# A change to a kernel

A Trainium2 kernel in Tile for eight cores. Each change is traced through the code before it is run; then its result is given, and at the end why.

## The inputs

From the reference program:

~~~python
D_MODEL = 1024
BATCH = 1
SEQ = 256
DEPTH = 2
N_EVEN = (DEPTH + 1) // 2
N_ODD = DEPTH // 2
POOL_WINDOWS = (2, 4, 8, 16)
POOL_GROUPS = len(POOL_WINDOWS)
POOL_GROUP_DIM = D_MODEL // POOL_GROUPS
SSM_EXPAND = 2
SSM_D_INNER = SSM_EXPAND * D_MODEL
SSM_HEAD_DIM = 64
SSM_N_HEADS = SSM_D_INNER // SSM_HEAD_DIM
SSM_N_GROUPS = 8
SSM_HEADS_PER_GROUP = SSM_N_HEADS // SSM_N_GROUPS
SSM_D_STATE = 128
SSM_CONV = 4
SSM_CHUNK = 128
SSM_BC_DIM = SSM_N_GROUPS * SSM_D_STATE
SSM_CONV_DIM = SSM_D_INNER + 2 * SSM_BC_DIM
SSM_IN_DIM = SSM_D_INNER + SSM_CONV_DIM + SSM_N_HEADS
D_FF_DENSE = 2816
N_EXPERTS = 8
TOP_K = 2
D_FF_EXPERT = 3584
NORM_EPS = 1e-6
SSM_NORM_EPS = 1e-5
DT_MIN = 1e-3
DT_MAX = 1e-1
kernel_name = "hybrid_pool_ssd_moe_trunk"
_drawn_inputs = setup_float32
def setup_float32(seed: int = 0) -> dict:
    key = jax.random.key(0)
    ks = jax.random.split(key, 32)
    f32 = jnp.float32
    def nrm(k, shape, fan_in):
        return jax.random.normal(k, shape, f32) * (fan_in ** -0.5)
    def gain(k, shape):
        return 1.0 + 0.1 * jax.random.normal(k, shape, f32)
    dt0 = jnp.exp(jax.random.uniform(ks[14], (N_ODD, SSM_N_HEADS), f32)
                  * (np.log(DT_MAX) - np.log(DT_MIN)) + np.log(DT_MIN))
    dt_bias = dt0 + jnp.log(-jnp.expm1(-dt0))
    return {
        "x": jax.random.normal(ks[0], (BATCH, SEQ, D_MODEL), f32),
        "pool_norm_w": gain(ks[1], (N_EVEN, D_MODEL)),
        "pool_w": nrm(ks[2], (N_EVEN, POOL_GROUPS, POOL_GROUP_DIM, POOL_GROUP_DIM), POOL_GROUP_DIM),
        "pool_scale": 0.5 + 0.05 * jax.random.normal(ks[3], (N_EVEN, D_MODEL), f32),
        "dense_norm_w": gain(ks[4], (N_EVEN, D_MODEL)),
        "dense_w_gate": nrm(ks[5], (N_EVEN, D_MODEL, D_FF_DENSE), D_MODEL),
        "dense_w_up": nrm(ks[6], (N_EVEN, D_MODEL, D_FF_DENSE), D_MODEL),
        "dense_w_down": nrm(ks[7], (N_EVEN, D_FF_DENSE, D_MODEL), D_FF_DENSE),
        "ssd_norm_w": gain(ks[8], (N_ODD, D_MODEL)),
        "ssd_w_in": nrm(ks[9], (N_ODD, D_MODEL, SSM_IN_DIM), D_MODEL),
        "ssd_conv_w": 0.5 * jax.random.normal(ks[10], (N_ODD, SSM_CONV, SSM_CONV_DIM), f32),
        "ssd_conv_b": 0.02 * jax.random.normal(ks[11], (N_ODD, SSM_CONV_DIM), f32),
        "ssd_dt_bias": dt_bias,
        "ssd_a_log": jnp.log(jax.random.uniform(ks[12], (N_ODD, SSM_N_HEADS), f32, 1.0, 16.0)),
        "ssd_d": gain(ks[13], (N_ODD, SSM_N_HEADS)),
        "ssd_gate_norm_w": gain(ks[15], (N_ODD, SSM_D_INNER)),
        "ssd_w_out": nrm(ks[16], (N_ODD, SSM_D_INNER, D_MODEL), SSM_D_INNER),
        "moe_norm_w": gain(ks[17], (N_ODD, D_MODEL)),
        "moe_w_router": nrm(ks[18], (N_ODD, D_MODEL, N_EXPERTS), D_MODEL),
        "moe_w_gate": nrm(ks[19], (N_ODD, N_EXPERTS, D_MODEL, D_FF_EXPERT), D_MODEL),
        "moe_w_up": nrm(ks[20], (N_ODD, N_EXPERTS, D_MODEL, D_FF_EXPERT), D_MODEL),
        "moe_w_down": nrm(ks[21], (N_ODD, N_EXPERTS, D_FF_EXPERT, D_MODEL), D_FF_EXPERT),
        "final_norm_w": gain(ks[22], (D_MODEL,)),
    }
def setup_float32(seed=0):
    import zlib
    import numpy as np
    out = dict(_drawn_inputs(seed))
    spreads = {}
    factors = {}
    for name, (base, spread) in spreads.items():
        noise = np.random.default_rng([zlib.crc32(name.encode()), seed]).standard_normal(out[name].shape)
        drawn = base * np.exp(spread * noise) if base else spread * noise
        out[name] = __import__('jax').numpy.asarray(drawn.astype(out[name].dtype))
    for name, factor in factors.items():
        out[name] = (out[name] * factor).astype(out[name].dtype)
    return out
def setup_inputs():
    return {k: jnp.asarray(v).astype(jnp.bfloat16) for k, v in setup_float32(0).items()}
~~~

## The kernel

This version passes the check below. Parts that the changes do not touch are left out, as marked.

~~~python
from concourse import mybir
import concourse.bass as bass
BF = mybir.dt.bfloat16
F32 = mybir.dt.float32
FH = mybir.dt.float16
I32 = mybir.dt.int32
U32 = mybir.dt.uint32
ALU = mybir.AluOpType
ACTF = mybir.ActivationFunctionType
ET = mybir.EngineType
A8 = ("core_a", "core_b", "hbm")
D = 1024
NK = 8
# ... lines 14 to 16 left out
CH = 2
# ... lines 18 to 36 left out
def kernel(tc, ins, outs):
    nc = tc.nc
    pid_sp = nc.sync.partition_id()
    pid_dve = nc.vector.partition_id()
    with tc.manual_schedule(engines={ET.PE, ET.Activation, ET.DVE, ET.Pool, ET.SP}):
        body(tc, ins, outs, pid_sp, pid_dve)
def body(tc, ins, outs, pid_sp, pid_dve):
    nc = tc.nc
    out = outs[0]
    PE, ACT, DVE, POOL, SP = nc.tensor, nc.scalar, nc.vector, nc.gpsimd, nc.sync
    x = ins["x"]
    G = [list(range(8))]
    def after(inst, *befores):
        for b in befores:
            tc.add_manual_dep(inst.ins, b.ins.name, mybir.DependencyInfo(mybir.DependencyClass.Sync, mybir.DependencyReason.DATA),
                              reason="bulk load behind the exchange")
    with (
        tc.sbuf_pool(name="const", bufs=1) as cst,
# ... lines 55 to 64 stand in the diff
        identf = cst.tile([128, 128], F32, name="identf")
        dmat = cst.tile([128, 256], BF, name="dmat")
        mask = cst.tile([128, 256], BF, name="mask")
        uinc = cst.tile([128, 256], BF, name="uinc")
        ustr = cst.tile([128, 128], BF, name="ustr")
        ones = cst.tile([128, 128], BF, name="ones")
        maskn = cst.tile([128, 128], BF, name="maskn")
        sel = cst.tile([128, 64], BF, name="sel")
        sel1 = cst.tile([128, 64], BF, name="sel1")
        sel16 = cst.tile([128, 16], BF, name="sel16")
        iota = cst.tile([128, 256], BF, name="iota")
        mhalf = cst.tile([128, 2], F32, name="mhalf")
        vecs = cst.tile([128, NK, 4], F32, name="vecs")
        cwc = cst.tile([128, 4, 5], F32, name="cwc")
        gwc = cst.tile([128, 2], F32, name="gwc")
# ... lines 80 to 99 stand in the diff
        wtiles = []
        issued = [0]
        LF = NCH - 2
        seq = [(c, i, slice(0, D)) for c in range(LF) for i in range(3)]
        seq += [(c, i, None) for c in (LF, LF + 1) for i in range(2)]
        seq += [(c, 2, slice(h * 512, (h + 1) * 512)) for h in range(2) for c in (LF, LF + 1)]
        def bulk(n, gate=()):
            for _ in range(n):
                if issued[0] >= len(seq):
                    return
                c, i, cols = seq[issued[0]]
                if c >= len(wtiles):
                    pool = pools[1] if WA <= c < WA + WB else pools[0]
                    wtiles.append((pool.tile([128, NK, CH * 128], BF, tag="mg", name=f"mg{c}"),
                                   pool.tile([128, NK, CH * 128], BF, tag="mu", name=f"mu{c}"),
                                   pool.tile([128, CH, D], BF, tag="md", name=f"md{c}")))
                if i < 2:
                    dst, src = wtiles[c][i][:], (mg, mu)[i][:, :, c * CH * 128:(c + 1) * CH * 128]
                else:
                    dst, src = wtiles[c][2][:, :, cols], md[:, c * CH:(c + 1) * CH, cols]
                dm = SP.dma_start(out=dst, in_=src)
                after(dm, *gate)
                gate = ()
                issued[0] += 1
# ... lines 124 to 127 left out
        ):
            def pst(shape, name):
                return ps.tile(shape, F32, tag="p", bufs=7, name=name)
            def psmall(shape, name):
                return ps.tile(shape, F32, tag="s", bufs=1, name=name)
# ... lines 133 to 160 left out
            xown = p1.tile([32, D], BF, name="xown")
# ... lines 162 to 169 left out
            SP.dma_start(out=wi[:, :, 0:256], in_=win[:, :, bass.ds(pid_sp * 256, 256)])
            cwr = p1.tile([5, 512], BF, name="cwr")
            for src, dst in ((ins["ssd_conv_w"][0], cwr[0:4, :]), (ins["ssd_conv_b"], cwr[4:5, :])):
                SP.dma_start(out=dst[:, 0:256], in_=src[:, bass.ds(pid_sp * 256, 256)])
                SP.dma_start(out=dst[:, 256:384], in_=src[:, bass.ds(pid_sp * 128 + 2048, 128)])
                SP.dma_start(out=dst[:, 384:512], in_=src[:, bass.ds(pid_sp * 128 + 3072, 128)])
            SP.dma_start(out=wo[:], in_=ins["ssd_w_out"][0].rearrange("(c p) d -> p c d", p=128))
            bulk(2)
            ioti = p1.tile([128, 256], I32, tag="io", name="ioti")
            POOL.iota(ioti[:], pattern=[[1, 256]], base=0, channel_multiplier=-1)
            iotj = p1.tile([128, 256], I32, name="iotj")
            POOL.iota(iotj[:], pattern=[[1, 256]], base=0, channel_multiplier=0)
# ... lines 182 to 198 stand in the diff
            DVE.tensor_scalar(mask[:], dmat[:], 0.0, None, ALU.is_ge)
            full = p1.tile([128, 4, 256], BF, name="full")
            for g, w in enumerate(WINS):
                DVE.tensor_scalar(full[:, g, :], dmat[:], float(w), 1.0 / w, ALU.is_lt, ALU.mult)
            DVE.tensor_tensor(full[:], full[:], mask[:].unsqueeze(1).broadcast_to([128, 4, 256]), ALU.mult)
            DVE.tensor_copy(iota[:], iotj[:])
            cnt16 = p1.tile([128, 4, 16], F32, name="cnt16")
            for g, w in enumerate(WINS):
                DVE.tensor_scalar(cnt16[:, g, :], iota[:, 0:16], 1.0, float(w), ALU.add, ALU.min)
            DVE.reciprocal(cnt16[:], cnt16[:])
            fx = p1.tile([128, 4, 16], F32, name="fx")
# ... lines 210 to 220 left out
            for t in range(2):
                ACT.activation(sq1[:].rearrange("p k f -> p (k f)")[:, t * D:(t + 1) * D], xt[:, t, :], ACTF.Square,
                               accum_out=ss0[:, t:t + 1])
# ... lines 224 to 241 left out
            pscp = [pst([128, 512], f"pscp{i}") for i in range(2)]
            psc = p1.tile([128, D], BF, tag="t2", name="psc")
            for i in range(2):
                PE.matmul(pscp[i][:], lhsT=ones[0:1, :], rhs=psr[:, i * 512:(i + 1) * 512], start=True, stop=True)
                ACT.copy(psc[:, i * 512:(i + 1) * 512], pscp[i][:])
            columns(0)
            DVE.tensor_scalar(vecs[:, :, 1], vecs[:, :, 1], 0.0625, None, ALU.mult)
            vrow[1] = p1.tile([2, D], BF, tag="vr", name="vrow1")
            for i, n in enumerate(("ssd_norm_w", "moe_norm_w")):
                POOL.dma_start(out=vrow[1][i:i + 1, :], in_=ins[n][0:1, :])
            POOL.dma_start(out=gwr[:], in_=ins["ssd_gate_norm_w"][0].rearrange("(c p) -> c p", p=128))
            POOL.dma_start(out=dtb[:], in_=ins["ssd_dt_bias"][0:1, :].broadcast_to([128, 4]))
# ... lines 254 to 260 stand in the diff
            h1T = p1.tile([128, NK, 256], FH, name="h1T")
            def pws_(g):
                for c in range(2):
                    DVE.tensor_tensor(pws[:, 2 * g + c, :], pw[:, 2 * g + c, :], psc[:, g * 256:(g + 1) * 256], ALU.mult)
            def pool_a(g):
                pp = pst([128, 2, 256], f"pp{g}")
# ... lines 267 to 307 left out
            pTown = p1.tile([128, NK, 2, 16], FH, name="pTown")
            DVE.tensor_copy(pTown[:], pT[:].rearrange("p k (t i) -> p k t i", t=2)[:, :, :, bass.ds(pid_dve * 16, 16)])
            s1 = psmall([128, 2], "s1")
            ms1 = p1.tile([128, 2], F32, name="ms1")
            rs1 = p1.tile([128, 2], F32, name="rs1")
            rs1s = p1.tile([128, 2], F32, name="rs1s")
            hT = p1.tile([128, 3, 256], FH, name="hT")
            rs1row = p1.tile([128, 256], F32, tag="z1", name="rs1row")
            gus = []
            DVE.tensor_copy(identf[:], identb[:])
            sgf = p1.tile([128, 16], F32, name="sgf")
            DVE.reduce_sum(sgf[:], identb[:].rearrange("q (r i) -> q i r", r=8), mybir.AxisListType.X)
            DVE.tensor_copy(sel16[:], sgf[:])
            DVE.memset(sel[:], 0.0)
# ... lines 322 to 327 stand in the diff
            DVE.tensor_scalar(maskn[:], mask[:, 0:128], 30000.0, -30000.0, ALU.mult, ALU.add)
            for f, (f0, fn) in enumerate(FT):
                gu = pst([128, 2, 256], f"gu{f}")
                gus.append(gu)
# ... lines 332 to 334 left out
                if f == 0:
                    for t in range(2):
                        for k in range(NK):
                            PE.matmul(s1[:, t:t + 1], lhsT=sq1[:, k, t * 128:(t + 1) * 128], rhs=ones[:, 0:1],
# ... lines 339 to 372 left out
            for t in range(2):
                for dh in range(2):
                    pos_[t, dh] = pst([128, 512], f"po{t}{dh}")
            for f, (f0, fn) in enumerate(FT):
                for t in range(2):
                    for dh in range(2):
                        PE.matmul(pos_[t, dh][:], lhsT=hT[0:fn, f, t * 128:(t + 1) * 128], rhs=wd[0:fn, f, dh * 512:(dh + 1) * 512],
                                  start=(f == 0), stop=(f == 2))
            w1 = []
            for t in range(2):
                e0 = DVE.tensor_scalar(send1[:, t, 0:512], pos_[t, 0][:], rs1s[:, t:t + 1], None, ALU.mult)
# ... lines 384 to 410 stand in the diff
            PE.matmul(gps[:], lhsT=gwr[:], rhs=identb[0:2, 0:2], start=True, stop=True)
            DVE.tensor_scalar(gwc[:], gps[:], 1.0 / 128, None, ALU.mult)
            for i in (3, 0, 1):
                diags(i)
# ... lines 415 to 421 stand in the diff
        wpB_cm = tc.sbuf_pool(name="wtsB", bufs=WB)
        pools[1] = wpB_cm.__enter__()
        with (
            tc.sbuf_pool(name="ph2", bufs=1, reuse_waits="tile") as p2,
            tc.psum_pool(name="ps2", bufs=1, reuse_waits="tile") as ps,
        ):
            def pst(shape, name):
                return ps.tile(shape, F32, tag="p", bufs=7, name=name)
            def psmall(shape, name):
                return ps.tile(shape, F32, tag="s", bufs=1, name=name)
            x2T = p2.tile([128, NK, 256], FH, name="x2T")
            w2()
            pts = []
            for kk in range(4):
                pt = pst([128, 2, 256], f"pt{kk}")
# ... lines 437 to 443 stand in the diff
            ms2 = p2.tile([128, 2], F32, name="ms2")
            rs2 = p2.tile([128, 2], F32, name="rs2")
            zs = p2.tile([128, 2, 256], F32, name="zs")
# ... lines 447 to 453 stand in the diff
                if kk < 3:
                    DVE.tensor_tensor(x2T[:, 2 * kk:2 * kk + 2, :], pts[kk][:], sc.broadcast_to([128, 2, 256]), ALU.mult)
                else:
                    for e in range(2):
                        ACT.activation(x2T[:, 2 * kk + e, :], pts[kk][:, e, :], ACTF.Copy, scale=sc[:, e, :])
            square(1)
            DVE.tensor_scalar(ms2[:], ss2[:], 1.0 / D, 1e-6 / 256, ALU.mult, ALU.add)
            POOL.tensor_tensor(rs2[:], ms2[:], mhalf[:], ALU.pow)
            pre = p2.tile([128, 4, 264], FH, name="pre")
            DVE.memset(pre[:, :, 0:8], 0.0)
            cv = p2.tile([128, 4, 256], FH, name="cv")
# ... lines 465 to 606 left out
            for t in range(2):
                for c in range(2):
                    PE.matmul(ysp[:, t:t + 1], lhsT=ysq[:, c, t * 128:(t + 1) * 128], rhs=ones[:, 0:1], start=(c == 0), stop=(c == 1))
            yss = p2.tile([128, 2], F32, name="yss")
            s3b = send3[:, :, D:D + 2].bitcast(BF)
            w3 = []
            DVE.tensor_copy(send3[:, 0, 0:512], pq[0, 0][:])
            ACT.copy(send3[:, 0, 512:1024], pq[0, 1][:])
            DVE.tensor_copy(yss[:], ysp[:])
            DVE.tensor_copy(s3b[:, :, 0], yss[:])
            DVE.tensor_tensor(s3b[:, :, 1], yss[:], s3b[:, :, 0], ALU.subtract)
            w3.append(a2a(recv3[:, 0, :], send3[:, 0, :]))
            e0 = DVE.tensor_copy(send3[:, 1, 0:512], pq[1, 0][:])
            e1 = ACT.copy(send3[:, 1, 512:1024], pq[1, 1][:])
# ... lines 621 to 703 stand in the diff
                PE.matmul(warm_ps[:], lhsT=identb[:], rhs=wo[:, 0, 0:512], start=True, stop=True)
        with (
            tc.sbuf_pool(name="ph3", bufs=1, reuse_waits="tile") as p3,
            tc.psum_pool(name="ps3", bufs=1, reuse_waits="tile") as ps,
        ):
            XcT = p3.tile([128, NK, 256], BF, name="XcT")
            yTs = p3.tile([128, NK, 256], BF, name="yTs")
            yc = p3.tile([128, 2, D], BF, name="yc")
            P = p3.tile([128, 2, 256], BF, name="P")
            PT = p3.tile([128, 2, 256], BF, name="PT")
            gcol = p3.tile([128, 2], F32, name="gcol")
            POOL.memset(yTs[:], 0.0)
            POOL.memset(yc[:, 1, :], 0.0)
            def bank(tag, name, shape=(128, 2, 256)):
                return ps.tile(list(shape), F32, tag=tag, bufs=1, name=name)
# ... lines 719 to 731 stand in the diff
            PE.matmul(pos[:, 0:1], lhsT=ustr[:], rhs=mk[:, 0:1], start=True, stop=True)
            PE.matmul(pos[:, 1:2], lhsT=ustr[:], rhs=mk[:, 1:2], start=True, stop=False)
            PE.matmul(pos[:, 1:2], lhsT=ones[:], rhs=mk[:, 0:1], start=False, stop=True)
            off = p3.tile([128, 2], F32, name="off")
            DVE.tensor_scalar(off[:], mk[:], -1000.0, 1000.0, ALU.mult, ALU.add)
            cntf = p3.tile([1, 2], F32, name="cntf")
            cnt = p3.tile([1, 4], I32, name="cnt")
            DVE.tensor_scalar(cnt[:, 0:1], pos[0:1, 2:3], 1.0, None, ALU.max)
            posm = p3.tile([128, 2], F32, name="posm")
            DVE.tensor_tensor(posm[:], pos[:, 0:2], off[:], ALU.add)
            for t in range(2):
                DVE.tensor_scalar(P[:, t, :], iota[:], posm[:, t:t + 1], None, ALU.is_equal)
# ... lines 744 to 750 stand in the diff
            rp_ = PE.shape_register(0)
            PE.move_shape([rp_], [[(1, n_pe)]])
            ra = ACT.shape_register(0)
# ... lines 754 to 770 stand in the diff
            n2_dve = DVE.value_load(cnt[0:1, 1:2], min_val=1, max_val=256)
            r2_, r3_ = PE.shape_register(1), PE.shape_register(2)
            PE.move_shape([r2_], [[(1, n2_pe)]])
            PE.move_shape([r3_], [[(1, n3_pe)]])
            ra2 = ACT.shape_register(1)
            ACT.move_shape([ra2], [[(1, n2_act)]])
            rv2 = DVE.shape_register(1)
            DVE.move_shape([rv2], [[(1, n2_dve)]])
            ya = [bank(f"ya{i}", f"ya{i}") for i in range(4)]
# ... lines 780 to 790 left out
            def hidden(f):
                gu = gus[f % 2]
                sg = p3.tile([128, 256], F32, tag="sg", bufs=3, name=f"msg{f}")
                ACT.activation(sg[:], gu[:, 0, :], ACTF.Silu)
                hx = p3.tile([128, 256], BF, tag="hx", bufs=4, name=f"hx{f}")
                DVE.tensor_tensor(hx[:], gu[:, 1, :], sg[:], ALU.mult)
                hxs[f] = hx
            def down(f):
                wdc = wtiles[f // CH][2]
                j = f % CH
                for k in range(NK):
                    PE.matmul(ya[k // 2][:, k % 2, :].shape_from_register(rp_), lhsT=wdc[:, j, k * 128:(k + 1) * 128],
                              rhs=hxs[f][:].shape_from_register(rp_), start=(f == 0 and k % 2 == 0), stop=(f == NF - 1),
                              skip_group_check=True)
# ... lines 805 to 812 stand in the diff
                gate_up(f)
                down(f - 2)
                if f == 3:
                    ptp = bank("s", "ptp")
                    for cb_ in range(2):
                        for t in range(2):
                            PE.matmul(ptp[:, cb_, t * 128:(t + 1) * 128], lhsT=P[:, t, cb_ * 128:(cb_ + 1) * 128], rhs=identb[:],
                                      start=True, stop=True)
                    ACT.copy(PT[:], ptp[:])
            for i in range(4):
                ACT.activation(yTs[:, 2 * i:2 * i + 2, :].shape_from_register(ra), ya[i][:].shape_from_register(ra), ACTF.Copy)
# ... lines 824 to 826 left out
            for i in range(4):
                for cb_ in range(2):
                    for k in range(2):
# ... lines 830 to 833 left out
                        PE.matmul(o, lhsT=yTs[:, 2 * i + k, cb_ * 128:(cb_ + 1) * 128], rhs=r, start=(k == 0 and cb_ == 0), stop=False,
                                  skip_group_check=True)
# ... lines 836 to 854 left out
            send6 = p3.tile([128, 2, 2, 512], BF, name="send6")
            ops = {}
            def combine(dh, tags):
                c = slice(dh * 512, (dh + 1) * 512)
                for t in range(2):
                    ops[t, dh] = bank(tags[t], f"op{t}{dh}", (128, 512))
                    PE.matmul(ops[t, dh][:], lhsT=PT[:, 0, t * 128:(t + 1) * 128], rhs=yc[:, 0, c], start=True, stop=False, skip_group_check=True)
                    for j in range(2):
                        PE.matmul(ops[t, dh][:, j * 256:(j + 1) * 256].shape_from_register(r2_), lhsT=PT[:, 1, t * 128:(t + 1) * 128],
                                  rhs=yc[:, 1, dh * 512 + j * 256:dh * 512 + (j + 1) * 256].shape_from_register(r2_),
                                  start=False, stop=True, skip_group_check=True)
                DVE.tensor_scalar(send6[:, dh, 0, :], ops[0, dh][:], gcol[:, 0:1], None, ALU.mult)
# ... lines 867 to 899 stand in the diff
            flip(1, FL + 3)
            evac_y(1)
            combine(0, ("gu2", "s"))
            sem6, sem6b, sem7 = q.pop(0), q.pop(0), q.pop(0)
            inc6 = cc.remote_dma_broadcast_einops(rv6[:, 0], send6[:, 0], remote_sem=sem6, rearrange="R (S p) t d -> S (R p) t d")
            combine(1, ("ya0", "ya2"))
# ... lines 906 to 936 stand in the diff
~~~

## The check

Each version is built for the chip and then run in the instruction-level simulator with its race detector on. The run must end, and the outputs must be finite and agree with the reference within bounds. A version can fail by a data race, a semaphore race, a deadlock, NaN or inf, wrong values, a read of memory that it has not written, or a refusal by the build. The simulator fills memory that was never written with NaN and refuses most reads of bytes that still belong to an earlier tile. Tile gives a tile its slot at its first write; tiles of one tag take their slots in the order in which the code first writes them, while other ready work may be reordered; a deadlock over slots is found when the kernel is built. The race detector takes semaphore waits and drains, with what follows from them, as order. Queue order serves between TensorE's matmuls and transposes, except in the row-tile case below; on another engine it does not order a compute instruction's write after an earlier compute instruction's read, whatever the distance. It also counts as data races, when nothing orders them, two engines on one PSUM bank and 32-partition quadrant, reads included; two matmuls from different row tiles of one tiling mode into one bank and quadrant; and two Pool instructions in which different Q7 cores both read or both write the same 16 partitions, the cores being counted from each operand's start partition. A wait on an engine's compute instruction covers its earlier compute instructions. Most reads of SBUF or PSUM bytes last written under another tensor's name are refused, padding included.

## Change 1, to the kernel above

~~~diff
--- before.py
+++ after.py
@@ -55,10 +55,11 @@
         tc.sbuf_pool(name="wts", bufs=WA) as wp,
     ):
         recv1 = cst.tile([128, 2, D], FH, name="recv1")
-        x2full = cst.tile([128, 2, D], FH, name="x2full")
+        x2full = cst.tile([128, 8, 256], FH, name="x2full")
         recv3 = cst.tile([128, 2, R3W], FH, name="recv3")
-        h3full = cst.tile([128, 2, D], FH, name="h3full")
-        gtf = cst.tile([8, 2, 8, 16], FH, name="gtf")
+        h3full = cst.tile([128, 8, 256], FH, name="h3full")
+        gtf = cst.tile([128, 2, 8], FH, name="gtf")
+        mrf = cst.tile([128, 2, 8], FH, name="mrf")
         recv6 = recv1[:].bitcast(BF)
         rsf = cst.tile([128, 2, 1], F32, name="rsf")
         identb = cst.tile([128, 128], BF, name="identb")
@@ -80,20 +81,20 @@
         diag = cst.tile([128, 16, 128], BF, name="diag")
         wr = cst.tile([128, NK, 8], BF, name="wr")
         wrw = cst.tile([128, NK, 8], F32, name="wrw")
-        fnw = cst.tile([32, D], BF, name="fnw")
+        fnw = cst.tile([128, 256], BF, name="fnw")
         dtb = cst.tile([128, 4], BF, name="dtb")
         alog = cst.tile([128, 4], BF, name="alog")
         abc = cst.tile([128, 4], F32, name="abc")
         dsk = cst.tile([128, 4], BF, name="dsk")
         diagd = cst.tile([128, 2, 128], BF, name="diagd")
         dcol = cst.tile([128, 2], F32, name="dcol")
-        ohp = cst.tile([8, 1], BF, name="ohp")
         dum = cst.tile([128, 1], F32, name="dum")
         wi = cst.tile([128, NK, 772], BF, name="wi")
         wo = cst.tile([128, 2, D], BF, name="wo")
-        x2own = cst.tile([32, D], F32, name="x2own")
-        x2ownT = cst.tile([128, NK, 32], F32, name="x2ownT")
-        x3T = cst.tile([128, NK, 32], F32, name="x3T")
+        x2own = cst.tile([128, 256], F32, name="x2own")
+        x3r = cst.tile([128, 256], FH, name="x3r")
+        sel4 = cst.tile([128, 2, 128], BF, name="sel4")
+        rep4 = cst.tile([128, 128], F32, name="rep4")
         mg = ins["moe_w_gate"][0, 0].rearrange("(k p) f -> p k f", p=128)
         mu = ins["moe_w_up"][0, 0].rearrange("(k p) f -> p k f", p=128)
         md = ins["moe_w_down"][0, 0].rearrange("(k p) d -> p k d", p=128)
@@ -182,17 +183,19 @@
             POOL.memset(mhalf[:], -0.5)
             POOL.memset(ones[:], 1.0)
             gwr = p1.tile([2, 128], BF, name="gwr")
-            coll = tc.collective(replica_groups=G, sems=10, shared_outs=[
-                recv1[:], x2full[:], recv3[:], h3full[:], gtf[:], rsf[:]])
+            coll = tc.collective(replica_groups=G, sems=11, shared_outs=[
+                recv1[:], x2full[:], recv3[:], h3full[:], gtf[:], mrf[:], rsf[:]])
             cc = coll.__enter__()
             q = list(cc.sems)
             def a2a(dst, src):
                 sem = q.pop(0)
                 inc = cc.remote_dma_broadcast_einops(dst, src, remote_sem=sem, rearrange="R (S p) d -> S (R p) d")
                 return lambda: cc.wait_inc(sem, inc, acquire=[dst])
-            def gather_rows(dst, src):
+            def gather(dst, src, a, sem):
+                return cc.remote_dma_broadcast_einops(dst, src, remote_sem=sem, repeat="R (a p) d -> S (R p) a d", sizes={"a": a})
+            def gather_rows(dst, src, a=8):
                 sem = q.pop(0)
-                inc = cc.remote_dma_broadcast_einops(dst, src, remote_sem=sem, repeat="R (t p) d -> S (R p) t d", sizes={"t": 2})
+                inc = gather(dst, src, a, sem)
                 return lambda: cc.wait_inc(sem, inc, acquire=[dst])
             DVE.tensor_copy(dmat[:], ioti[:])
             DVE.tensor_scalar(identb[:], dmat[:, 0:128], 0.0, None, ALU.is_equal)
@@ -254,7 +257,9 @@
             POOL.dma_start(out=alog[:], in_=ins["ssd_a_log"][0:1, :].broadcast_to([128, 4]))
             POOL.dma_start(out=dsk[:], in_=ins["ssd_d"][0:1, :].broadcast_to([128, 4]))
             POOL.dma_start(out=wr[:], in_=ins["moe_w_router"][0].rearrange("(k p) e -> p k e", p=128))
-            POOL.dma_start(out=fnw[:], in_=ins["final_norm_w"][:].unsqueeze(0).broadcast_to([32, D]))
+            for g in range(4):
+                POOL.dma_start(out=fnw[32 * g:32 * g + 32, :],
+                               in_=ins["final_norm_w"][256 * g:256 * g + 256].unsqueeze(0).broadcast_to([32, 256]))
             warm(4, "wm4", zt[:])
             pws = p1.tile([128, NK, 256], FH, name="pws")
             pT = p1.tile([128, NK, 256], FH, name="pT")
@@ -322,6 +327,12 @@
             DVE.tensor_copy(sel[:, 0:16], sgf[:])
             DVE.tensor_copy(sel[:, 48:64], sgf[:])
             DVE.tensor_scalar(sel1[:], sel[:], 16.0, None, ALU.mult)
+            for t in range(2):
+                DVE.tensor_copy(sel4[:, t, :].rearrange("p (g i) -> p g i", g=4),
+                                sel[:, t * 32:(t + 1) * 32].unsqueeze(1).broadcast_to([128, 4, 32]))
+            sgr = p1.tile([128, 32], F32, name="sgr")
+            DVE.reduce_sum(sgr[:], identb[:].rearrange("p (g i) -> p i g", g=4), mybir.AxisListType.X)
+            DVE.tensor_copy(rep4[:].rearrange("p (g i) -> p g i", g=4), sgr[:].unsqueeze(1).broadcast_to([128, 4, 32]))
             DVE.memset(uinc[:], 1.0)
             DVE.tensor_copy(uinc[:, 0:128], mask[:, 0:128])
             DVE.tensor_scalar(ustr[:], dmat[:, 0:128], 0.0, None, ALU.is_gt)
@@ -384,27 +395,26 @@
                 e1 = ACT.activation(send1[:, t, 512:1024], pos_[t, 1][:], ACTF.Copy, scale=rs1s[:, t:t + 1])
                 w1.append(a2a(recv1[:, t, :], send1[:, t, :]))
             bulk(1, gate=(e0, e1))
-            own = [pst([32, 512], f"own{dh}") for dh in range(2)]
-            for dh in range(2):
-                PE.matmul(own[dh][:], lhsT=identb[0:32, 0:32], rhs=xown[:, dh * 512:(dh + 1) * 512],
-                          start=True, stop=False, skip_group_check=True)
-                for g in (2 * dh, 2 * dh + 1):
-                    for c in range(2):
-                        PE.matmul(own[dh][:, (g % 2) * 256:(g % 2 + 1) * 256], lhsT=pTown[:, 2 * g + c, :, :].rearrange("p t i -> p (t i)"),
-                                  rhs=pws[:, 2 * g + c, :], start=False, stop=False, skip_group_check=True)
+            own = pst([128, 256], "own")
+            for g in range(4):
+                r = slice(32 * g, 32 * g + 32)
+                PE.matmul(own[r, :], lhsT=identb[0:32, 0:32], rhs=xown[:, g * 256:(g + 1) * 256], start=True, stop=False,
+                          skip_group_check=True)
+                for c in range(2):
+                    PE.matmul(own[r, :], lhsT=pTown[:, 2 * g + c, :, :].rearrange("p t i -> p (t i)"),
+                              rhs=pws[:, 2 * g + c, :], start=False, stop=False, skip_group_check=True)
             ACT.activation(abc[:], alog[:], ACTF.Exp)
-            x2s = p1.tile([32, D], FH, tag="t2", name="x2s")
+            x2s = p1.tile([128, 256], FH, tag="t2", name="x2s")
             for t in range(2):
                 w1[t]()
-                for dh in range(2):
-                    PE.matmul(own[dh][:], lhsT=sel1[:, t * 32:(t + 1) * 32],
-                              rhs=recv1[:, t, dh * 512:(dh + 1) * 512], start=False, stop=(t == 1), skip_group_check=True)
-            g0 = DVE.tensor_scalar(x2s[:, 0:512], own[0][:], 0.0625, None, ALU.mult)
-            g1 = ACT.activation(x2s[:, 512:1024], own[1][:], ACTF.Copy, scale=0.0625)
+                for g in range(4):
+                    PE.matmul(own[32 * g:32 * g + 32, :], lhsT=sel1[:, t * 32:(t + 1) * 32],
+                              rhs=recv1[:, t, g * 256:(g + 1) * 256], start=False, stop=(t == 1), skip_group_check=True)
+            g0 = DVE.tensor_scalar(x2s[:], own[:], 0.0625, None, ALU.mult)
             w2 = gather_rows(x2full[:], x2s[:])
-            bulk(13, gate=(g0, g1))
-            DVE.tensor_copy(x2own[:, 0:512], own[0][:])
-            ACT.copy(x2own[:, 512:1024], own[1][:])
+            bulk(13, gate=(g0,))
+            ACT.copy(x2own[:], own[:])
+            DVE.tensor_tensor(wrw[:], wr[:], vecs[:, :, 3:4].broadcast_to([128, NK, 8]), ALU.mult)
             ACT.activation(dum[:], dum[:], ACTF.Softplus)
             DVE.tensor_scalar(abc[:], abc[:], -1.0, None, ALU.mult)
             gps = psmall([128, 2], "gps")
@@ -415,7 +425,6 @@
             for c in range(2):
                 DVE.tensor_copy(dcol[0:64, c:c + 1], dsk[0:64, 2 * c:2 * c + 1])
                 DVE.tensor_copy(dcol[64:128, c:c + 1], dsk[64:128, 2 * c + 1:2 * c + 2])
-            DVE.tensor_copy(ohp[:], identb[0:8, bass.ds(pid_dve, 1)])
             for c in range(2):
                 DVE.tensor_scalar(diagd[:, c, :], identb[:], dcol[:, c:c + 1], None, ALU.mult)
             warm(9, "wm7", wi[:, 0, 0:512])
@@ -437,7 +446,7 @@
                 for e in range(2):
                     k = 2 * kk + e
                     for t in range(2):
-                        PE.matmul(pt[:, e, t * 128:(t + 1) * 128], lhsT=x2full[:, t, k * 128:(k + 1) * 128], rhs=identb[:],
+                        PE.matmul(pt[:, e, t * 128:(t + 1) * 128], lhsT=x2full[:, 2 * kk + t, e * 128:(e + 1) * 128], rhs=identb[:],
                                   start=True, stop=True)
                 pts.append(pt)
             ss2 = p2.tile([128, 2], F32, name="ss2")
@@ -447,7 +456,8 @@
             zt_ = p2.tile([128, 2, 256], F32, tag="zt", name="zt_")
             junk2 = p2.tile([128, 2, R3W], BF, tag="jk", name="junk2")
             def square(t):
-                ACT.activation(junk2[:, t, 0:D], x2full[:, t, :], ACTF.Square, accum_out=ss2[:, t:t + 1])
+                ACT.activation(junk2[:, t, 0:D].rearrange("p (g d) -> p g d", g=4), x2full[:].rearrange("p (g t) d -> p t g d", t=2)[:, t],
+                               ACTF.Square, accum_out=ss2[:, t:t + 1])
             square(0)
             for kk in range(4):
                 sc = vecs[:, 2 * kk:2 * kk + 2, 2:3]
@@ -621,83 +631,85 @@
             w3.append(a2a(recv3[:, 1, :], send3[:, 1, :]))
             bulk(5, gate=(e0, e1))
             ACT.activation(dum[:], dum[:], ACTF.Silu)
+            xop = pst([128, 2, 128], "xop")
+            for j in range(2):
+                PE.matmul(xop[:, j, :], lhsT=x2own[:, j * 128:(j + 1) * 128], rhs=identf[:], start=True, stop=True)
+            x2ownT = p2.tile([128, 2, 128], F32, name="x2ownT")
+            DVE.tensor_copy(x2ownT[:], xop[:])
+            l2p = pst([32, 8], "l2p")
             for k in range(NK):
-                DVE.tensor_scalar(wrw[:, k, :], wr[:, k, :], vecs[:, k, 3:4], None, ALU.mult)
-            xop = pst([128, NK, 32], "xop")
-            for k in range(NK):
-                PE.matmul(xop[:, k, :], lhsT=x2own[:, k * 128:(k + 1) * 128], rhs=identf[0:32, 0:32], start=True, stop=True)
-            DVE.tensor_copy(x2ownT[:], xop[:])
+                PE.matmul(l2p[:], lhsT=x2ownT[:, k % 2, 32 * (k // 2):32 * (k // 2) + 32], rhs=wrw[:, k, :],
+                          start=(k == 0), stop=(k == NK - 1))
+            l2 = p2.tile([32, 8], F32, name="l2")
+            DVE.tensor_copy(l2[:], l2p[:])
             warm_ps = psmall([128, 512], "wm2")
-            for _ in range(1):
+            for _ in range(5):
                 PE.matmul(warm_ps[:], lhsT=identb[:], rhs=wo[:, 0, 0:512], start=True, stop=True)
             for w in w3:
                 w()
-            sp3 = psmall([32, 1], "sp3")
+            sp3 = psmall([128, 1], "sp3")
             for t in range(2):
                 for i in range(2):
-                    PE.matmul(sp3[:], lhsT=sel[:, t * 32:(t + 1) * 32], rhs=recv3[:, t, D + i:D + i + 1].bitcast(BF),
+                    PE.matmul(sp3[:], lhsT=sel4[:, t, :], rhs=recv3[:, t, D + i:D + i + 1].bitcast(BF),
                               start=(t == 0 and i == 0), stop=(t == 1 and i == 1))
+            sq_ = pst([128, 256], "sum3")
+            for g in range(4):
+                for t in range(2):
+                    PE.matmul(sq_[32 * g:32 * g + 32, :], lhsT=sel[:, t * 32:(t + 1) * 32], rhs=recv3[:, t, g * 256:(g + 1) * 256],
+                              start=(t == 0), stop=(t == 1), skip_group_check=True)
             x3p = pst([128, NK, 32], "x3p")
             for k in range(NK):
                 for t in range(2):
                     PE.matmul(x3p[:, k, t * 16:(t + 1) * 16], lhsT=recv3[:, t, k * 128:(k + 1) * 128], rhs=sel16[:],
                               start=True, stop=True)
-            m3 = p2.tile([32, 1], F32, name="m3")
+            m3 = p2.tile([128, 1], F32, name="m3")
             DVE.tensor_scalar(m3[:], sp3[:], 1.0 / 2048, 1e-5 / 4096, ALU.mult, ALU.add)
-            rs3 = p2.tile([32, 1], F32, name="rs3")
-            POOL.tensor_tensor(rs3[:], m3[:], mhalf[0:32, 0:1], ALU.pow)
-            r3p = psmall([128, 32], "r3p")
-            PE.matmul(r3p[:], lhsT=rs3[:].broadcast_to([32, 128]), rhs=identf[0:32, 0:32], start=True, stop=True)
-            rs3row = p2.tile([128, 32], F32, name="rs3row")
-            DVE.tensor_copy(rs3row[:], r3p[:])
-            DVE.tensor_tensor(x3T[:], x3p[:], rs3row[:].unsqueeze(1).broadcast_to([128, NK, 32]), ALU.mult)
-            DVE.tensor_tensor(x3T[:], x3T[:], x2ownT[:], ALU.add)
-            sq3 = p2.tile([128, NK, 32], BF, name="sq3")
-            ACT.activation(sq3[:], x3T[:], ACTF.Square)
-            x3b = p2.tile([128, NK, 32], FH, name="x3b")
-            DVE.tensor_tensor(x3b[:], x3T[:], vecs[:, :, 3:4].broadcast_to([128, NK, 32]), ALU.mult)
-            lgp = psmall([32, 16], "lgp")
+            rs3 = p2.tile([128, 1], F32, name="rs3")
+            POOL.tensor_tensor(rs3[:], m3[:], mhalf[:, 0:1], ALU.pow)
+            DVE.scalar_tensor_tensor(x3r[:], sq_[:], rs3[:], x2own[:], ALU.mult, ALU.add)
+            sT = p2.tile([128, NK, 32], F32, name="sT")
+            DVE.tensor_copy(sT[:], x3p[:])
+            sq3 = p2.tile([128, 256], BF, name="sq3")
+            ss4 = p2.tile([128, 1], F32, name="ss4")
+            ACT.activation(sq3[:], x3r[:], ACTF.Square, scale=1.0 / 32, accum_out=ss4[:])
+            lgp = pst([32, 8], "lgp")
+            m4p = psmall([128, 1], "m4p")
             for k in range(NK):
-                PE.matmul(lgp[:, 8:9], lhsT=sq3[:, k, :], rhs=ones[:, 0:1], start=(k == 0), stop=(k == NK - 1))
-            for k in range(NK):
-                PE.matmul(lgp[:, 0:8], lhsT=x3T[:, k, :], rhs=wrw[:, k, :], start=(k == 0), stop=(k == NK - 1))
-            m4 = p2.tile([32, 1], F32, name="m4")
-            DVE.tensor_scalar(m4[:], lgp[:, 8:9], 1.0 / D, 1e-6, ALU.mult, ALU.add)
-            rs4 = p2.tile([32, 1], F32, name="rs4")
-            POOL.tensor_tensor(rs4[:], m4[:], mhalf[0:32, 0:1], ALU.pow)
-            h3p = [pst([32, 512], f"h3p{i}") for i in range(2)]
-            for k in range(NK):
-                PE.matmul(h3p[k // 4][:, (k % 4) * 128:(k % 4 + 1) * 128], lhsT=x3b[:, k, :], rhs=identb[:], start=True, stop=True)
+                PE.matmul(lgp[:], lhsT=sT[:, k, :], rhs=wrw[:, k, :], start=(k == 0), stop=(k == NK - 1))
+            PE.matmul(m4p[:], lhsT=rep4[:], rhs=ss4[:], start=True, stop=True)
             lg = p2.tile([32, 8], F32, name="lg")
-            DVE.tensor_copy(lg[:], lgp[:, 0:8])
+            DVE.scalar_tensor_tensor(lg[:], lgp[:], rs3[0:32, :], l2[:], ALU.mult, ALU.add)
+            m4 = p2.tile([128, 1], F32, name="m4")
+            DVE.tensor_scalar(m4[:], m4p[:], 1e-6, None, ALU.add)
+            rs4 = p2.tile([128, 1], F32, name="rs4")
+            POOL.tensor_tensor(rs4[:], m4[:], mhalf[:, 0:1], ALU.pow)
             mx = p2.tile([32, 8], F32, name="mx")
             DVE.max(out=mx[:], in_=lg[:])
             ix = p2.tile([32, 8], U32, name="ix")
             DVE.max_index(out=ix[:], in_max=mx[:], in_values=lg[:])
-            dm = p2.tile([32, 1], F32, name="dm")
-            DVE.tensor_scalar(dm[:], mx[:, 0:1], mx[:, 1:2], 0.5, ALU.subtract, ALU.mult)
-            th = p2.tile([32, 1], F32, name="th")
-            ACT.activation(th[:], dm[:], ACTF.Tanh, scale=rs4[:])
-            h3s = p2.tile([32, D], FH, name="h3s")
-            ACT.activation(h3s[:, 512:1024], h3p[1][:], ACTF.Copy, scale=rs4[:])
             ixf = p2.tile([32, 2], F32, name="ixf")
             DVE.tensor_copy(ixf[:], ix[:, 0:2])
             ga = p2.tile([32, 8], F32, name="ga")
             gb = p2.tile([32, 8], F32, name="gb")
             gd = p2.tile([32, 8], F32, name="gd")
+            mrow = p2.tile([32, 8], FH, name="mrow")
             DVE.tensor_scalar(ga[:], iota[0:32, 0:8], ixf[:, 0:1], 0.5, ALU.is_equal, ALU.mult)
             DVE.tensor_scalar(gb[:], iota[0:32, 0:8], ixf[:, 1:2], 0.5, ALU.is_equal, ALU.mult)
+            DVE.tensor_tensor(mrow[:], ga[:], gb[:], ALU.add)
+            sem5 = q.pop(0)
+            inc5 = gather(mrf[:], mrow[:], 2, sem5)
+            h3s = p2.tile([128, 256], FH, name="h3s")
+            DVE.tensor_scalar(h3s[:], x3r[:], rs4[:], None, ALU.mult)
+            w4 = gather_rows(h3full[:], h3s[:])
+            dm = p2.tile([32, 1], F32, name="dm")
+            DVE.tensor_scalar(dm[:], mx[:, 0:1], mx[:, 1:2], 0.5, ALU.subtract, ALU.mult)
+            th = p2.tile([32, 1], F32, name="th")
+            ACT.activation(th[:], dm[:], ACTF.Tanh, scale=rs4[0:32, :])
             DVE.tensor_tensor(gd[:], ga[:], gb[:], ALU.subtract)
-            DVE.tensor_tensor(gb[:], ga[:], gb[:], ALU.add)
-            DVE.scalar_tensor_tensor(ga[:], gd[:], th[:], gb[:], ALU.mult, ALU.add)
-            g2 = DVE.tensor_scalar(h3s[:, 0:512], h3p[0][:], rs4[:], None, ALU.mult)
-            w4 = gather_rows(h3full[:], h3s[:])
-            gtp = psmall([8, 32], "gtp")
-            PE.matmul(gtp[:], lhsT=ga[:], rhs=identf[0:32, 0:32], start=True, stop=True)
-            gts = p2.tile([8, 32], FH, name="gts")
-            g3 = DVE.tensor_copy(gts[:], gtp[:])
-            sem5 = q.pop(0)
-            inc5 = cc.remote_dma_broadcast_einops(gtf[:], gts[:], remote_sem=sem5, repeat="R e (t i) -> S e t R i", sizes={"t": 2})
+            gts = p2.tile([32, 8], FH, name="gts")
+            g3 = DVE.scalar_tensor_tensor(gts[:], gd[:], th[:], mrow[:], ALU.mult, ALU.add)
+            sem5b = q.pop(0)
+            inc5b = gather(gtf[:], gts[:], 2, sem5b)
             bulk(3 * (WA + WB) - issued[0], gate=(g3,))
             warm_ps = psmall([128, 512], "wm3")
             for _ in range(4):
@@ -719,13 +731,9 @@
             gus = [bank(f"gu{i}", f"gux{i}") for i in range(2)]
             for i in range(2):
                 DVE.memset(gus[i][:], 0.0)
-            w4()
-            cc.wait_inc(sem5, inc5, acquire=[gtf[:]])
-            gcp = bank("s", "gcp", (128, 2))
-            for t in range(2):
-                PE.matmul(gcp[:, t:t + 1], lhsT=gtf[:, t, :, :].rearrange("e r i -> e (r i)"), rhs=ohp[:], start=True, stop=True)
+            cc.wait_inc(sem5, inc5, acquire=[mrf[:]])
             mk = p3.tile([128, 2], BF, name="mk")
-            DVE.tensor_scalar(mk[:], gcp[:], 0.0, None, ALU.is_gt)
+            DVE.tensor_scalar(mk[:], mrf[:].rearrange("p t e -> p e t")[:, bass.ds(pid_dve, 1), :], 0.0, None, ALU.is_gt)
             pos = bank("ya0", "pos", (128, 4))
             PE.matmul(pos[:, 2:3], lhsT=ones[:], rhs=mk[:, 0:1], start=True, stop=False)
             PE.matmul(pos[:, 2:3], lhsT=ones[:], rhs=mk[:, 1:2], start=False, stop=True)
@@ -744,7 +752,6 @@
             DVE.tensor_scalar(cntf[:, 0:1], pos[0:1, 2:3], 128.5, 255.0, ALU.is_gt, ALU.mult)
             DVE.tensor_scalar(cntf[:, 1:2], pos[0:1, 2:3], 128.5, 127.0, ALU.is_gt, ALU.mult)
             DVE.tensor_scalar(cnt[:, 1:3], cntf[:], 1.0, None, ALU.add)
-            DVE.tensor_copy(gcol[:], gcp[:])
             n_pe = PE.value_load(cnt[0:1, 0:1], min_val=1, max_val=256)
             n_act = ACT.value_load(cnt[0:1, 0:1], min_val=1, max_val=256)
             n_dve = DVE.value_load(cnt[0:1, 0:1], min_val=1, max_val=256)
@@ -754,17 +761,24 @@
             ACT.move_shape([ra], [[(1, n_act), (256, 2)]])
             rv = DVE.shape_register(0)
             DVE.move_shape([rv], [[(1, n_dve), (256, 2)]])
+            ra1 = ACT.shape_register(2)
+            ACT.move_shape([ra1], [[(1, n_act)]])
+            rv1 = DVE.shape_register(2)
+            DVE.move_shape([rv1], [[(1, n_dve)]])
+            w4()
             xcp = [bank(f"ya{(i + 1) % 4}", f"xcp{i}") for i in range(4)]
             for k in range(NK):
                 for t in range(2):
-                    PE.matmul(xcp[k // 2][:, k % 2, :].shape_from_register(rp_), lhsT=h3full[:, t, k * 128:(k + 1) * 128],
+                    PE.matmul(xcp[k // 2][:, k % 2, :].shape_from_register(rp_), lhsT=h3full[:, 2 * (k // 2) + t, (k % 2) * 128:(k % 2 + 1) * 128],
                               rhs=P[:, t, :].shape_from_register(rp_), start=(t == 0), stop=(t == 1))
-            for i in range(4):
-                o = XcT[:, 2 * i:2 * i + 2, :]
-                if i % 2:
-                    ACT.activation(o.shape_from_register(ra), xcp[i][:].shape_from_register(ra), ACTF.Copy)
+            for k in range(NK):
+                o, r, sc = XcT[:, k, :], xcp[k // 2][:, k % 2, :], vecs[:, k, 3:4]
+                if (k // 2) % 2:
+                    ACT.activation(o.shape_from_register(ra1), r.shape_from_register(ra1), ACTF.Copy, scale=sc)
                 else:
-                    DVE.tensor_copy(o.shape_from_register(rv), xcp[i][:].shape_from_register(rv))
+                    DVE.tensor_scalar(o.shape_from_register(rv1), r.shape_from_register(rv1), sc, None, ALU.mult)
+            cc.wait_inc(sem5b, inc5b, acquire=[gtf[:]])
+            DVE.tensor_copy(gcol[:], gtf[:].rearrange("p t e -> p e t")[:, bass.ds(pid_dve, 1), :])
             n2_pe = PE.value_load(cnt[0:1, 1:2], min_val=1, max_val=256)
             n3_pe = PE.value_load(cnt[0:1, 2:3], min_val=1, max_val=128)
             n2_act = ACT.value_load(cnt[0:1, 1:2], min_val=1, max_val=256)
@@ -805,8 +819,6 @@
                 if j == CH - 1:
                     bulk(3)
             FL = LF * CH
-            x3h = p3.tile([128, NK, 32], FH, name="x3h")
-            DVE.tensor_copy(x3h[:], x3T[:])
             gate_up(0)
             gate_up(1)
             for f in range(2, FL + 2):
@@ -867,33 +879,28 @@
                 ACT.activation(send6[:, dh, 1, :], ops[1, dh][:], ACTF.Copy, scale=gcol[:, 1:2])
             rv6 = recv6.rearrange("p h (t d) -> p h t d", t=2)
             fin = {}
-            def residual(dh, tags):
-                for j in range(2):
-                    fin[dh, j] = bank(tags[j], f"fin{dh}{j}", (32, 256))
-                    for i in range(2):
-                        k = 4 * dh + 2 * j + i
-                        PE.matmul(fin[dh, j][:, i * 128:(i + 1) * 128], lhsT=x3h[:, k, :], rhs=identb[:], start=(i == 0), stop=False,
-                                  skip_group_check=True)
-            ss5 = p3.tile([32, 4], F32, name="ss5")
-            junk5 = p3.tile([32, 256], BF, name="junk5")
-            send7 = p3.tile([32, 2, 512], FH, name="send7")
-            x4 = x2full[:].rearrange("p h (t d) -> p h t d", t=2)
+            def residual(dh, tag):
+                r = slice(64 * dh, 64 * dh + 64)
+                fin[dh] = bank(tag, f"fin{dh}", (128, 256))
+                PE.matmul(fin[dh][r, :], lhsT=identb[:, r], rhs=x3r[:], start=True, stop=False, skip_group_check=True)
+            ss5 = p3.tile([128, 1], F32, name="ss5")
+            junk5 = p3.tile([128, 256], BF, name="junk5")
+            send7 = p3.tile([128, 256], FH, name="send7")
             def finish(dh):
-                for j in range(2):
-                    for t in range(2):
-                        PE.matmul(fin[dh, j][:], lhsT=sel[:, t * 32:(t + 1) * 32], rhs=rv6[:, dh, t, j * 256:(j + 1) * 256],
-                                  start=False, stop=(t == 1), skip_group_check=True)
-                for j in range(2):
-                    DVE.tensor_tensor(send7[:, dh, j * 256:(j + 1) * 256], fin[dh, j][:],
-                                      fnw[:, dh * 512 + j * 256:dh * 512 + (j + 1) * 256], ALU.mult)
-                    i = 1 - j
-                    ACT.activation(junk5[:], fin[dh, i][:], ACTF.Square, scale=1.0 / 32, accum_out=ss5[:, 2 * dh + i:2 * dh + i + 1])
+                r = slice(64 * dh, 64 * dh + 64)
+                for t in range(2):
+                    for j in range(2):
+                        g = 2 * dh + j
+                        PE.matmul(fin[dh][32 * g:32 * g + 32, :], lhsT=sel[:, t * 32:(t + 1) * 32],
+                                  rhs=rv6[:, dh, t, j * 256:(j + 1) * 256], start=False, stop=(t == 1), skip_group_check=True)
+                ACT.activation(junk5[r, :], fin[dh][r, :], ACTF.Square, scale=1.0 / 32, accum_out=ss5[r, :])
+                DVE.tensor_tensor(send7[r, :], fin[dh][r, :], fnw[r, :], ALU.mult)
             flip(0, FL)
             flip(0, FL + 1)
             flip(0, FL + 2)
             flip(0, FL + 3)
             evac_y(0)
-            residual(0, ("gu0", "gu1"))
+            residual(0, "gu0")
             flip(1, FL)
             flip(1, FL + 1)
             flip(1, FL + 2)
@@ -906,31 +913,31 @@
             inc6b = 0
             for t in range(2):
                 inc6b += cc.remote_dma_broadcast_einops(rv6[:, 1, t], send6[:, 1, t], remote_sem=sem6b, rearrange="R (S p) d -> S (R p) d")
-            residual(1, ("gu2", "s"))
+            residual(1, "gu1")
             wt = bank("ya1", "warmb", (128, 512))
             for _ in range(3):
                 PE.matmul(wt[:], lhsT=identb[:], rhs=wo[:, 0, 0:512], start=True, stop=True)
             cc.wait_inc(sem6, inc6, acquire=[rv6[:, 0]])
             finish(0)
-            inc7 = cc.remote_dma_broadcast_einops(x4[:, 0], send7[:, 0], remote_sem=sem7, repeat="R (t p) d -> S (R p) t d", sizes={"t": 2})
+            inc7 = gather(x2full[:, 0:4, :], send7[0:64, :], 4, sem7)
             for _ in range(2):
                 PE.matmul(wt[:], lhsT=identb[:], rhs=wo[:, 0, 0:512], start=True, stop=True)
             cc.wait_inc(sem6b, inc6b, acquire=[rv6[:, 1]])
             finish(1)
-            inc7 += cc.remote_dma_broadcast_einops(x4[:, 1], send7[:, 1], remote_sem=sem7, repeat="R (t p) d -> S (R p) t d", sizes={"t": 2})
-            pre5 = p3.tile([32, 1], F32, name="pre5")
-            DVE.scalar_tensor_tensor(pre5[:], ss5[:, 0:1], 1e-6, ss5[:, 1:2], ALU.add, ALU.add)
+            inc7 += gather(x2full[:, 4:8, :], send7[64:128, :], 4, sem7)
+            mp5 = bank("s", "mp5", (128, 1))
+            PE.matmul(mp5[:], lhsT=rep4[:], rhs=ss5[:], start=True, stop=True)
             m5 = p3.tile([32, 1], F32, name="m5")
             rs5 = p3.tile([32, 1], F32, name="rs5")
-            DVE.scalar_tensor_tensor(m5[:], ss5[:, 2:3], pre5[:], ss5[:, 3:4], ALU.add, ALU.add)
+            DVE.tensor_scalar(m5[:], mp5[0:32, :], 1e-6, None, ALU.add)
             POOL.tensor_tensor(rs5[:], m5[:], mhalf[0:32, 0:1], ALU.pow)
-            inc7 += cc.remote_dma_broadcast_einops(rsf[:], rs5[:], remote_sem=sem7, repeat="R (t p) d -> S (R p) t d", sizes={"t": 2})
+            inc7 += gather(rsf[:], rs5[:], 2, sem7)
             cc.wait_inc(sem7, inc7, acquire=[x2full[:], rsf[:]])
-            res = p3.tile([128, 2, D], BF, name="res")
-            for t in range(2):
-                DVE.tensor_scalar(res[:, t, 0:512], x4[:, 0, t, :], rsf[:, t, :], None, ALU.mult)
-                DVE.tensor_scalar(res[:, t, 512:768], x4[:, 1, t, 0:256], rsf[:, t, :], None, ALU.mult)
-                ACT.activation(res[:, t, 768:1024], x4[:, 1, t, 256:512], ACTF.Copy, scale=rsf[:, t, :])
-                (SP, ACT)[t].dma_start(out=out[0, t * 128:(t + 1) * 128, :], in_=res[:, t, :])
+            res = p3.tile([128, 2, 4, 256], BF, name="res")
+            x4 = x2full[:].rearrange("p (g t) d -> p t g d", t=2)
+            for t in range(2):
+                DVE.tensor_scalar(res[:, t, 0:3, :], x4[:, t, 0:3, :], rsf[:, t, :], None, ALU.mult)
+                ACT.activation(res[:, t, 3, :], x4[:, t, 3, :], ACTF.Copy, scale=rsf[:, t, :])
+                (SP, ACT)[t].dma_start(out=out[0, t * 128:(t + 1) * 128, :].rearrange("p (g d) -> p g d", g=4), in_=res[:, t])
             coll.__exit__(None, None, None)
         wpB_cm.__exit__(None, None, None)
~~~

### Trace

1. Inventory, in diff order.
- Const pool: `x2full` and `h3full` become [128,8,256], `gtf` becomes [128,2,8], `mrf` is new, `fnw` and `x2own` become [128,256]. `x3r`, `sel4` and `rep4` are new. `ohp`, `x3T` and the const `x2ownT` go.
- Collective: `sems=11`, `mrf` shared, `gather` with factor `a`.
- `fnw` loads in four pieces. `sel4`, `sgr` and `rep4` are built.
- `own` becomes one bank of four quadrants. `x2s` is [128,256] in tag "t2". `wrw` moves earlier.
- `pt` and `square` take new indices into `x2full`.
- Router: `l2p`, `sum3`, `sT`, `m4p`. The mask travels on `sem5`, the gates on `sem5b`.
- Phase 3: `mk` from `mrf`, `gcol` from `gtf`, shape registers 2, `XcT` scaled per k.
- Finish: `fin` in "gu0"/"gu1", `ss5` [128,1], `mp5` in "s", a new `x4` view.

2. Semaphores. Pops are `w1` two, `w2` one, `w3` two, `sem5`, `w4`, `sem5b`, then `sem6`, `sem6b`, `sem7`: 11, equal to `sems=11`. `sem7` takes three sends and one wait on their sum. Every other one has one wait on its whole total, `sem6b` summing two sends.

3. Gather layout. With a=8, source partition 32g+16t+i splits as (a p), p=16, giving a=2g+t. So `x2full[:, 2g+t, :]` holds token half t, columns 256g on. The read `x2full[:, 2 * kk + t, e * 128:...]` for k=2kk+e matches at k=0, k=3 (kk=1, e=1, columns 384..511) and k=7. `square` picks [128,4,256] for its t, the same shape as the rearranged `junk2`. `h3full[:, 2 * (k // 2) + t, ...]` agrees. At the end a=4: `send7[64:128]` goes to slots 4..7, and its first row, 64, is g=2, t=0, slot 4.

4. `own` bank. Do four `start=True` matmuls in one bank clear each other? The Trainium skill's PSUM page gives the zero region on trn2 as the bank times the quadrants written. M is 32 at partition 32g, so each start clears only quadrant g. Nothing else starts there. All operands begin at SBUF partition 0, so no two different row tiles meet. Start 96 is an allowed column tile. Each quadrant gets the identity term, two pool terms and two `sel1` terms, as before.

5. `own` readers. `g0` on DVE and `ACT.copy(x2own[:], own[:])` read one bank. Is that a bank race? Both read the same tile, and Tile serializes same-bank accesses of two engines within a tensor. The old `fin[dh, j]` was likewise read by both. `x2s` is written whole before its send.

6. `wrw` moved. `wr` is loaded above by Pool. `vecs[:, :, 3]` must exist already: the `columns(1)` call is not printed, but its source `vrow1` is a `p1` tile and the stretch from the exchange to the end of `p1` is fully printed without it. The fill therefore lies earlier. The broadcast [128,NK,1] to [128,NK,8] is legal.

7. Selection matrices. `sgr[p,i]` is 1 where p mod 32 = i, so `rep4` sums the four groups into every group. `sel4` copies `sel` four times, after all the `sel` writes. `sp3` therefore gives token 16t+i in all groups.

8. Router arithmetic. `xop[:, j, 32g+n]` is x2 column 256g+128j+d of token n; `l2p` uses `k % 2` and `32 * (k // 2)`: k=0 (0,0), k=5 (1,64), k=7 (1,96). Correct. `lg = lgp*rs3 + l2` distributes the old sum x3·w. `sq3` uses scale 1/32, so `ss4` sums to x²/1024; `m4p` adds groups, then 1e-6. That equals the old mean. The norm weight dropped from `h3s` returns as `sc = vecs[:, k, 3:4]` on `XcT`.

9. Legality there. `x3r` takes one PSUM tensor `sq_`, pointer `rs3` and SBUF `x2own`; `lg` likewise has only `lgp` from PSUM. The `rep4`/`ss4` and `sT`/`wrw` pairs are both fp32. Pool `pow` operands all start at partition 0.

10. PSUM slots in phase 2. Tag "s" goes wm2, sp3, m4p, wm3: sp3 is freed by `m3`, which precedes `x3r` and so `m4p`. Tag "p" adds xop, l2p, sum3, x3p, lgp: five, with seven slots. The printed earlier `pq` readers precede them. x3r needs sp3 and sum3, both issued before the PE stalls on `sT`. No cycle appears.

11. Mask and gates. `mrow` holds 0.5 at the two experts; `gts = gd*th + mrow` equals the old gate. `mrf` is waited on (`sem5`) before `mk`, `gtf` (`sem5b`) before `gcol`, and `w4()` before the `xcp` matmuls. Each core issues all three sends before these waits, so no core blocks another. `mk[:]` is [128,2] and its input [128,1,2]: the element counts and order match. Whether the builder wants equal ranks is not shown, so no fault can rest on it.

12. `XcT`. k//2 odd goes to ACT, even to DVE, so no bank serves two engines. `ra1` and `rv1` have one dimension, matching [128,256]. Columns past n stay unwritten as before, and the visible count still bounds them through the same `cnt`. Index 2 on ACT and DVE collides with neither 0 nor 1.

13. Finish. `residual(dh)` has M=64 at 64·dh, clearing quadrants 2dh and 2dh+1; `finish` adds M=32 into them. `fin[1]` sits in "gu1", which the old code took before `flip(1, …)`, so the hidden flips after that point needed neither bank. `mp5` in "s" follows ops[1,0], already read into `send6`. `ss5` is fully written by the two halves before `mp5`. `m5` reads rows 0..31 of the summed result. `fnw[r]` matches column group g.

14. Overwriting `x2full` remotely. Local reads feed `x2T` and `ss2`, on which `send6` depends, and every peer waits for that before sending `send7`. Ordered.

15. Space. Const shrinks by several KiB; `p2` and `p3` trade small tiles. No overflow is suggested.

16. Weighing. No certain or possible fault came out of the printed lines. The riskiest new access is the four-quadrant accumulation in `own`, closed by M=32 starts at `own[r, :]` clearing quadrant g only; the rank difference at `mk` and `gcol` remains a small doubt. The forecast is a pass.

Verdict before the run: it passes the check (chance of passing: 77 in 100).

### Result

The version passed the check.

## Why change 1 passed

A near version read memory that it had not written, or went out of bounds:

~~~text
concourse.bass_interp.WorkerFailure: Worker process crashed during simulation: 1 (exit code 1), 2 (exit code 1), 3 (exit code 1), 4 (exit code 1), 5 (exit code 1), 6 (exit code 1), 7 (exit code 1), 8 (exit code 1)
Worker 1 raised RuntimeError: Attempt to read data for sbuf tensor vecs_126 (id: 26) accessed memory that's uninitialized
(The other workers' errors are in this exception's `raised`, and on stderr.)
~~~

From that version to this one:

~~~diff
--- before.py
+++ after.py
@@ -334,5 +334,4 @@
             DVE.reduce_sum(sgr[:], identb[:].rearrange("p (g i) -> p i g", g=4), mybir.AxisListType.X)
             DVE.tensor_copy(rep4[:].rearrange("p (g i) -> p g i", g=4), sgr[:].unsqueeze(1).broadcast_to([128, 4, 32]))
-            DVE.tensor_tensor(wrw[:], wr[:], vecs[:, :, 3:4].broadcast_to([128, NK, 8]), ALU.mult)
             DVE.memset(uinc[:], 1.0)
             DVE.tensor_copy(uinc[:, 0:128], mask[:, 0:128])
@@ -416,4 +415,5 @@
             bulk(13, gate=(g0,))
             ACT.copy(x2own[:], own[:])
+            DVE.tensor_tensor(wrw[:], wr[:], vecs[:, :, 3:4].broadcast_to([128, NK, 8]), ALU.mult)
             ACT.activation(dum[:], dum[:], ACTF.Softplus)
             DVE.tensor_scalar(abc[:], abc[:], -1.0, None, ALU.mult)
~~~

The most fragile move is that of `wrw`. The old code built it in the router stretch with `DVE.tensor_scalar(wrw[:, k, :], wr[:, k, :], vecs[:, k, 3:4], None, ALU.mult)`. The change builds it in phase 1 with one `tensor_tensor` over `vecs[:, :, 3:4]`. It must still come after the write of `vecs` column 3.

The near version differs only in where that line stands. There it came directly after the `rep4` copy, and the run ended with "sbuf tensor vecs_126 ... accessed memory that's uninitialized". In this version it follows `ACT.copy(x2own[:], own[:])` and the run passes. The fill of column 3 therefore stands between the two places. The printed lines between them contain no write of `vecs`, so it is in a left-out part of that stretch, likely a `columns(1)` call, which is not printed.

The deciding rule comes from the check and the message: most reads of bytes never written are refused, and the `tensor_tensor` read of `vecs` is one of them. Tile derives a read-after-write dependency from accesses already traced, so a read traced before the write has no producer to wait for.

The new `own` bank holds as well: each `start=True` matmul covers 32 partitions at `own[r, :]`, and the Trainium skill's PSUM page limits its clearing to the bank in the quadrants written.

On a chip. No chip run of this version is shown, and a pass in the simulator leaves that open.

The trace in hindsight. Step 6 decided it. It saw that `vecs[:, :, 3]` must be filled before the moved `wrw` line and placed the fill earlier, because the printed stretch after the exchange contains none. That rested on elimination around a left-out call; the pass and the near version's message now put the fill between the `rep4` copy and the new place of `wrw`.

Step 2's eleven pops match `sems=11`, and step 10's five "p" tiles fit seven slots.

Step 16 ranked `own` as riskiest, while the near version shows that the place of `wrw` was the narrower margin. The open doubt about ranks at `mk` and `gcol` is settled: the build accepted [128,2] against [128,1,2].

To carry over. When a precomputation is moved to an earlier phase, find the write of each operand slice it reads, here column 3 of `vecs`, and check that the new place comes after it in the code.
